# A change to a kernel

A Trainium2 kernel in raw Bass. Each change is traced through the code before it is run; then its result is given, and at the end why.

## The inputs

From the reference program:

~~~python
D_MODEL = 2048
BATCH = 1
SEQ = 256
DEPTH = 1
HEAD_DIM = 128
NSA_HEADS = 8
NSA_KV_GROUPS = 2
NSA_HEADS_PER_GROUP = NSA_HEADS // NSA_KV_GROUPS
NSA_WIDTH = NSA_HEADS * HEAD_DIM
NSA_KV = NSA_KV_GROUPS * HEAD_DIM
NSA_BRANCHES = 3
CMP_BLOCK = 32
CMP_STRIDE = 16
CMP_HIDDEN = 512
SEL_BLOCK = 64
N_SELECT = 16
WINDOW = 512
DIFF_HEADS = 4
DIFF_QK_DIM = 128
DIFF_V_DIM = 2 * DIFF_QK_DIM
DIFF_WIDTH = DIFF_HEADS * DIFF_V_DIM
MIX_WIDTH = NSA_WIDTH + DIFF_WIDTH
IN_SIZES = (NSA_WIDTH,
            NSA_KV, NSA_KV,
            NSA_KV, NSA_KV,
            NSA_KV, NSA_KV,
            NSA_HEADS * NSA_BRANCHES,
            NSA_WIDTH,
            2 * DIFF_HEADS * DIFF_QK_DIM,
            2 * DIFF_HEADS * DIFF_QK_DIM,
            DIFF_WIDTH,
            DIFF_WIDTH)
IN_WIDTH = sum(IN_SIZES)
Q_BLOCK = 128
ROPE_THETA = 10000.0
NORM_EPS = 1e-6
SUBLN_EPS = 1e-5
NEG_INF = -1e30
FORCE_SCORE = 1e9
kernel_name = 'hymba_nsa_diffattn_hybrid'
def setup_inputs(seed: int = 0) -> dict:
    key = jax.random.key(seed)
    ks = jax.random.split(key, 16)
    f32 = jnp.float32
    nrm = lambda k, shape, s: jax.random.normal(k, shape, f32) * s
    return {
        'x': nrm(ks[0], (BATCH, SEQ, D_MODEL), 1.0),
        'norm_w': 1.0 + nrm(ks[1], (DEPTH, D_MODEL), 0.01),
        'w_in': nrm(ks[2], (DEPTH, D_MODEL, IN_WIDTH), D_MODEL ** -0.5),
        'cmp_pos': nrm(ks[3], (DEPTH, CMP_BLOCK, HEAD_DIM), 0.1),
        'cmp_k_w1': nrm(ks[4], (DEPTH, CMP_BLOCK * HEAD_DIM, CMP_HIDDEN), (CMP_BLOCK * HEAD_DIM) ** -0.5),
        'cmp_k_w2': nrm(ks[5], (DEPTH, CMP_HIDDEN, HEAD_DIM), CMP_HIDDEN ** -0.5),
        'cmp_v_w1': nrm(ks[6], (DEPTH, CMP_BLOCK * HEAD_DIM, CMP_HIDDEN), (CMP_BLOCK * HEAD_DIM) ** -0.5),
        'cmp_v_w2': nrm(ks[7], (DEPTH, CMP_HIDDEN, HEAD_DIM), CMP_HIDDEN ** -0.5),
        'lam_q1': nrm(ks[8], (DEPTH, DIFF_QK_DIM), 0.1),
        'lam_k1': nrm(ks[9], (DEPTH, DIFF_QK_DIM), 0.1),
        'lam_q2': nrm(ks[10], (DEPTH, DIFF_QK_DIM), 0.1),
        'lam_k2': nrm(ks[11], (DEPTH, DIFF_QK_DIM), 0.1),
        'subln_w': 1.0 + nrm(ks[12], (DEPTH, DIFF_V_DIM), 0.01),
        'w_out': nrm(ks[13], (DEPTH, MIX_WIDTH, D_MODEL), MIX_WIDTH ** -0.5),
        'final_norm_w': 1.0 + nrm(ks[14], (D_MODEL,), 0.01),
    }
def setup_inputs(seed=0):
    import zlib
    import numpy as np
    out = dict(_drawn_inputs(seed))
    spreads = {}
    factors = {'norm_w': 8.0,
     'cmp_pos': 5.129,
     'lam_q1': 2.807,
     'lam_k1': 3.762,
     'lam_q2': 2.878,
     'subln_w': 8.0,
     'final_norm_w': 5.568}
    for name, (base, spread) in spreads.items():
        noise = np.random.default_rng([zlib.crc32(name.encode()), seed]).standard_normal(out[name].shape)
        drawn = base * np.exp(spread * noise) if base else spread * noise
        out[name] = __import__('jax').numpy.asarray(drawn.astype(out[name].dtype))
    for name, factor in factors.items():
        out[name] = (out[name] * factor).astype(out[name].dtype)
    return out
~~~

## The kernel

This version passes the check below. Parts that the changes do not touch are left out, as marked.

~~~python
from contextlib import ExitStack
import numpy as np
import concourse.bass as bass
from concourse import mybir
P = 128
D_MODEL, SEQ, HEAD = 2048, 256, 128
TT = SEQ // P
KT = D_MODEL // P
CH = 4
NB = 512
CMP_BLOCK, CMP_STRIDE, CMP_HIDDEN = 32, 16, 512
N_CMP = (SEQ - CMP_BLOCK) // CMP_STRIDE + 1
NC = 16
SCALE = float(HEAD) ** -0.5
NEG = -1e30
NORM_EPS, SUBLN_EPS = 1e-6, 1e-5
LAMBDA_INIT = 0.8 - 0.6
THETA = 10000.0
COLS = {}
_at = 0
for _n, _w in (("qa", 1024), ("kc", 256), ("vc", 256), ("ks", 256), ("vs", 256), ("kw", 256), ("vw", 256),
               ("gate", 24), ("za", 1024), ("qb", 1024), ("kb", 1024), ("vb", 1024), ("zb", 1024)):
    COLS[_n] = (_at, _w)
    _at += _w
IN_WIDTH = _at
N_GATE = 24
BLOCKS = [("kc", "vc"), ("ks", "kw"), ("vs", "vw"), ("qa", 0), ("qa", 1), ("qb", 0), ("kb", 0), ("qb", 1),
          ("kb", 1), ("vb", 0), ("vb", 1), ("za", 0), ("za", 1), ("zb", 0), ("zb", 1)]
N_IN = len(BLOCKS)
N_OUT = D_MODEL // NB
_in = [("in", b, j) for b in range(N_IN) for j in range(KT // CH)]
_cmp = [(w, 0, j) for w in ("ck", "cv") for j in range(CMP_BLOCK // CH)]
STREAM = _in[:9]
for _i in range(15):
    STREAM += [_in[9 + _i], _cmp[_i]]
STREAM += _cmp[15:] + _in[24:]
STREAM += [("out", n, j) for n in range(N_OUT) for j in range(KT // CH)]
N_CHUNKS = len(STREAM)
LAST = {s[:2]: c for c, s in enumerate(STREAM)}
ROPE = [0, 1, 3, 4, 5, 6, 7, 8]
HEADS_AT = {0: 7, 1: 9, 3: 23, 4: 31, 5: 42, 6: 46, 7: 50, 8: 54}
UNIT_AT = [40, 44, 48, 52, 56, 60]
N_UNITS = len(UNIT_AT)
N_A = 4
K_END, V_END = LAST["ck", 0], LAST["cv", 0]
W_PIECES = [(0, i, 1) for i in range(4)] + [(c, i, 2) for c in (1, 2, 3) for i in (0, 2)]
X_PIECES = [(0, 1), (1, 3), (4, 4), (8, 4), (12, 4)]
WARM_UP = 32
RAW, SPLIT = 4, 3
C_COS, C_SIN, C_ID, C_CADD, C_C01, C_SEL, C_HM, C_HALF = 0, 128, 256, 384, 416, 448, 480, 488
C_N = 492
def unit_a(u):
    return u // 2, 1 + u % 2
def program(nc, stream, w_gate, xT, x, norm_w, cmp_pos, ck_w2, cv_w2, lam, subln_w, final_w, consts, out):
    f32, f32r, bf16 = mybir.dt.float32, mybir.dt.float32r, mybir.dt.bfloat16
    ALU, ACT, AX = mybir.AluOpType, mybir.ActivationFunctionType, mybir.AxisListType
    with ExitStack() as ctx:
        base = (nc.sbuf_base + 31) // 32 * 32
        top = [base]
        def region(n):
            top[0] += n
            return top[0] - n
        def sb(name, shape, dt=f32, at=None):
            n = int(np.prod(shape[1:])) * (2 if dt == bf16 else 4)
            return nc.alloc_sbuf_tensor_at(name, shape, dt, offset=region((n + 31) // 32 * 32) if at is None else at)
# ... lines 66 to 69 left out
        wlo = sb("wlo", [P, SPLIT, CH * NB], f32r)
        r1, r2, r3 = region(32768), region(16384), region(8192)
        r_e, r_p = region(6144), region(6144)
        r_s = region(8192)
        stage = sb("stage", [P, TT, NB], at=r_s)
        stage2 = sb("stage2", [P, TT, NB], at=r_s + 4096)
        sq = sb("sq", [P, D_MODEL], at=r_s)
        const = sb("const", [P, C_N])
        const16 = sb("const16", [P, 2 * P], bf16)
        small = sb("small", [P, 64])
        gate = sb("gate", [P, TT, N_GATE])
        kcmpT = sb("kcmpT", [P, 2 * NC])
        nw = sb("nw", [P, KT])
        BLK = CMP_BLOCK * 64 + 64
# ... lines 84 to 97 left out
        ce = sb("ce", [P, TT, 8, NC], at=r1 + 24576 + 6144)
# ... lines 99 to 120 left out
        ident = const[:, C_ID:C_ID + 128]
# ... lines 122 to 136 left out
        def bank(name, n=1):
            return ctx.enter_context(nc.psum_tensor(name, [P, n, NB] if n > 1 else [P, NB], f32))
        acc = [bank(f"acc{i}") for i in range(3)]
        S = bank("S", 3)
        O = bank("O", 2)
        def acc_bank(n):
            return S[:, 0, :] if n == 3 else acc[n if n < 3 else (n - 4) % 3][:, :]
        def last_use(n):
            return None if n < 4 else n - 4 if n < 7 else n - 3
        def sem(name):
            return ctx.enter_context(nc.semaphore(name))
# ... lines 148 to 152 left out
        nw_in, x_in, const_in, subw_in, fw_in, w2_in, gw_in, lam_in = (
            sem(n) for n in ("nw_in", "x_in", "const_in", "subw_in", "fw_in", "w2_in", "gw_in", "lam_in"))
        h_hi, h_lo = sem("h_hi"), sem("h_lo")
        first_hi, first_lo = sem("first_hi"), sem("first_lo")
        x_squared, rstd_steps, tables = sem("x_squared"), sem("rstd_steps"), sem("tables")
        acc_done = sem("acc_done")
        acc_read = {"v": sem("acc_read_v"), "s": sem("acc_read_s")}
        rope_ready = sem("rope_ready")
        heads_turned, heads_taken = sem("heads_turned"), sem("heads_taken")
        mask_ready = sem("mask_ready")
        blk_zero, blk_sum, blk_hi, blk_lo = sem("blk_zero"), sem("blk_sum"), sem("blk_hi"), sem("blk_lo")
        hid_done, hid_taken, hid_turned, hid_act = (sem(n) for n in ("hid_done", "hid_taken", "hid_turned", "hid_act"))
        cmp_out, kcmp_ready, vbd_ready = sem("cmp_out"), sem("kcmp_ready"), sem("vbd_ready")
        gw_hi, gw_lo, g_done, g_taken, g_turned, g_exp, gates_ready = (
            sem(n) for n in ("gw_hi", "gw_lo", "g_done", "g_taken", "g_turned", "g_exp", "gates_ready"))
# ... lines 168 to 175 left out
        z_ready, zb_ready, z_turned, mix_f, mix_hi, mix_lo = (
            sem(n) for n in ("z_ready", "zb_ready", "z_turned", "mix_f", "mix_hi", "mix_lo"))
# ... lines 178 to 180 left out
        READERS = {b: "v" for b in range(N_IN + N_OUT)}
        READERS.update({0: "vs", 2: "s", 9: "s", 10: "s", 11: "s", 12: "s", 13: "s", 14: "s"})
        def reads(engine, uses):
            return sum(engine in READERS[n // TT] for n in range(uses))
        def block_of(c):
            kind, b, _ = STREAM[c]
            return b if kind == "in" else N_IN + b
        def ends(c):
            return c in LAST.values()
        def wait_used(eng, c):
            if c in (LAST["ck", 0], LAST["cv", 0]):
                eng.wait_ge(hid_done, 1 + (STREAM[c][0] == "cv"))
            elif ends(c):
                eng.wait_ge(acc_done, TT * (block_of(c) + 1))
            else:
                eng.wait_ge(chunk_used, sum(not ends(i) for i in range(c + 1)))
        def firsts(c, k):
            return sum(c2 < c or (c2 == c and k2 <= k) for c2, k2, n in W_PIECES if k2 + n < CH)
# ... lines 199 to 233 left out
            def link(ins):
                link.n += 1
                ins.then_inc(pstep, 1)
                pool.wait_ge(pstep, link.n)
# ... lines 238 to 254 left out
            def rope_sum(b):
                w = 2 * HEAD if b == 0 else NB
                for t in range(TT):
                    pool.wait_ge(acc_read["v"], reads("v", TT * b + t + 1))
                    pool.tensor_tensor(stage[:, t, 0:w], stage[:, t, 0:w], stage2[:, t, 0:w], ALU.add)\
                        .then_inc(rope_ready, 1)
            def head_norm(u):
                k = u - N_A
                f = (1.0 - LAMBDA_INIT) ** -2
                pool.wait_ge(ob_squared, 4 * (k + 1))
                if k:
                    pool.wait_ge(ob_ready, 4 * k)
                link(pool.tensor_scalar(rsb, ssb, f / (2 * HEAD), SUBLN_EPS * f, ALU.mult, ALU.add))
                pool.tensor_tensor(rsb, rsb, half, ALU.pow).then_inc(ob_rstd, 1)
# ... lines 269 to 283 left out
        def _(act):
            act.dma_start(nw[:, :], norm_w).then_inc(nw_in, 16)
            def split_hi(c):
                act.wait_ge(raw_in[c % RAW], 16 * (c // RAW))
                wait_used(act, c - SPLIT)
                act.activation(whi[:, c % SPLIT, :], raw[:, c % RAW, :], ACT.Copy).then_inc(hi_ready, 1)
            def split_hi_piece(i):
                c, k, n = W_PIECES[i]
                act.wait_ge(w_in[i], 16)
                if c >= SPLIT and k == 0:
                    wait_used(act, c - SPLIT)
                act.activation(whi[:, c % SPLIT, k * NB:(k + n) * NB], raw[:, c, k * NB:(k + n) * NB], ACT.Copy)\
                    .then_inc(hi_ready if k + n == CH else first_hi, 1)
            def h_hi_piece(k):
                act.activation(hT[0][:, k, :], xTs[:, k, :], ACT.Copy, scale=nw[:, k:k + 1]).then_inc(h_hi, 1)
            def start(c):
                for k in range(CH * c, CH * (c + 1)):
                    for p, (k0, _) in enumerate(X_PIECES):
                        if k == k0:
                            act.wait_ge(xT_in[p], 16)
                    h_hi_piece(k)
                    for i, (c2, k2, _) in enumerate(W_PIECES):
                        if CH * c2 + k2 == k:
                            split_hi_piece(i)
            def use_done(b, t):
                act.wait_ge(acc_done, TT * b + t + 1)
                return acc_bank(TT * b + t)
            def take_vc():
                for t in range(TT):
                    a = use_done(0, t)
                    act.activation(stage[:, t, NB // 2:NB], a[:, NB // 2:NB], ACT.Copy, scale=rstd[:, t:t + 1])\
                        .then_inc(acc_read["s"], 1)
            def take_v(b, t):
                a = use_done(b, t)
                dst = va[:, t, :] if b == 2 else vb[:, t, (b - 9) * NB:(b - 8) * NB]
                act.activation(dst, a[:, :], ACT.Copy, scale=rstd[:, t:t + 1]).then_inc(acc_read["s"], 1)
            def take_heads(b):
                n = ROPE.index(b)
                dst = {0: kvcT[:, :, :], 1: kaT[:, :, :], 3: qaT[:, 0:4, :], 4: qaT[:, 4:8, :], 5: qbT[:, 0:4, :],
                       6: kbT[:, 0:4, :], 7: qbT[:, 4:8, :], 8: kbT[:, 4:8, :]}[b]
                for t in range(TT):
                    act.wait_ge(heads_turned, TT * n + t + 1)
                    act.activation(dst[:, :, t * P:(t + 1) * P], S[:, 1 + t, :].rearrange("p (h q) -> p h q", h=4),
                                   ACT.Copy, scale=SCALE if b in (3, 4, 5, 7) else 1.0).then_inc(heads_taken, 1)
            def take_hid(k):
                act.wait_ge(hid_done, k + 1)
                if k:
                    act.wait_ge(hid_turned, k)
                act.activation(hid[:, :], O[0:64, k, :], ACT.Copy).then_inc(hid_taken, 1)
            def silu_hid(k):
                act.wait_ge(hid_turned, k + 1)
                src = O[:, 0, 0:4 * 2 * NC].rearrange("p (k g n) -> p k g n", k=4, g=2)
                if k == 0:
                    act.activation(hidT[:, :, :], O[:, 0, 0:4 * 2 * NC].rearrange("p (k n) -> p k n", k=4), ACT.Silu)\
                        .then_inc(hid_act, 1)
                else:
                    for g in range(2):
                        act.activation(hidT8[:, :, 4 * g:4 * g + 4, :],
                                       src[:, :, g:g + 1, :].to_broadcast([P, 4, 4, NC]), ACT.Silu).then_inc(hid_act, 1)
            def exps(u):
                for t in range(TT):
                    act.wait_ge(max_ready, TT * u + t + 1)
                    for i in range(4):
                        src = S[:, 0, i * P:(i + 1) * P] if t == 0 else \
                            S[:, 1 + i // 2, (i % 2) * SEQ:(i % 2 + 1) * SEQ]
                        act.activation((e0 if t == 0 else e1)[:, i, :], src, ACT.Exp,
                                       bias=nmax[:, 4 * t + i:4 * t + i + 1],
                                       accum_out=sums[:, 4 * t + i:4 * t + i + 1]).then_inc(exp_done, 1)
            def take_pT(u):
                w = NB if u < N_A else NB // 2
                if u:
                    act.wait_ge(pv_done, TT * u)
                for k in range(3):
                    act.wait_ge(probs_turned, 3 * u + k + 1)
                    act.activation(pT[:, k, 0:w], S[:, k, 0:w], ACT.Copy).then_inc(pT_ready, 1)
            def take_oa(g):
                for t in range(TT):
                    act.wait_ge(pv_done, TT * (2 * g + 1) + t + 1)
                    act.activation(oaT[:, t, 4 * g:4 * g + 4, :], O[:, t, :].rearrange("p (h q) -> p h q", h=4),
                                   ACT.Copy).then_inc(o_taken, 1)
            def square_ob(u):
                for t in range(TT):
                    act.wait_ge(pv_done, TT * u + t + 1)
                    for h in range(2):
                        j = 2 * t + h
                        if u > N_A and j == 0:
                            act.wait_ge(ob_squared, 4 * (u - N_A))
                            act.wait_ge(ob_rstd, u - N_A)
                        act.activation(junk[:, t, h * SEQ:(h + 1) * SEQ], O[:, t, h * SEQ:(h + 1) * SEQ], ACT.Square,
                                       accum_out=ssb[:, j:j + 1]).then_inc(ob_squared, 1)
            def silu_z(b, t):
                k = b - 11
                a = use_done(b, t)
                if k:
                    act.wait_ge(z_turned, TT * (k - 1) + t + 1)
                act.activation(stage[:, t, :], a[:, :], ACT.Silu, scale=rstd[:, t:t + 1])\
                    .then_inc(acc_read["s"], 1)
            def mix_hi_part(b):
                k = b - 11
                for t in range(TT):
                    d = mixT[k // 2][0][:, 4 * (k % 2):4 * (k % 2) + 4, t * P:(t + 1) * P]
                    if k < 2:
                        act.wait_ge(mix_f, TT * k + t + 1)
                        src = stage2[:, t, :]
                    else:
                        act.wait_ge(z_turned, TT * k + t + 1)
                        src = S[:, t, :]
                    act.activation(d, src.rearrange("p (h q) -> p h q", h=4), ACT.Copy).then_inc(mix_hi, 1)
            def square_y(n, t):
                act.wait_ge(acc_read["v"], reads("v", TT * (N_IN + n) + t + 1))
                if n:
                    act.wait_ge(y_squared, TT * (n - 1) + t + 1)
                else:
                    act.wait_ge(ob_squared, 8)
                act.activation(junk[:, t, :], x_nat[:, t, n * NB:(n + 1) * NB], ACT.Square,
                               accum_out=ssy[:, 4 * t + n:4 * t + n + 1]).then_inc(y_squared, 1)
            act.wait_ge(nw_in, 16)
            start(0)
            act.dma_start(const[:, :], consts).then_inc(const_in, 16)
            act.dma_start(posT[:, :], cmp_pos).then_inc(const_in, 16)
            start(1)
            def take(c, t):
                for b in (2, 9, 10):
                    if c == LAST["in", b]:
                        take_v(b, t)
                for b in range(11, N_IN):
                    if c == LAST["in", b]:
                        silu_z(b, t)
            for c in range(N_CHUNKS):
# ... lines 413 to 425 left out
                    for t in range(TT):
                        if t:
                            act.wait_ge(x_squared, t)
                        act.activation(sq[:, :], x_nat[:, t, :], ACT.Square, accum_out=ssq[:, t:t + 1])\
                            .then_inc(x_squared, 1)
                if c == 6:
                    act.wait_ge(rstd_steps, 2)
                    take_vc()
                if c == 8:
                    take_heads(0)
                if c == 9:
                    for k, w in enumerate(("ck", "cv")):
                        act.wait_ge(blk_sum, k + 1)
                        act.activation(blk[w][:, 0:CMP_BLOCK * 64].rearrange("p (l s n) -> p l s n", l=CMP_BLOCK, s=2)[:, :, 0, :],
                                       blkf[w][:, :, :, :].rearrange("p l g n -> p l (g n)"), ACT.Copy).then_inc(blk_hi, 1)
                if c == 9:
                    act.wait_ge(gw_in, 16)
                    act.wait_ge(blk_zero, 5)
                    act.activation(gw[:, 0:KT * 64].rearrange("p (k j) -> p k j", k=KT)[:, :, 0:N_GATE], gwf[:, :, :],
                                   ACT.Copy).then_inc(gw_hi, 1)
                if c == 10:
                    take_heads(1)
                if c == 12:
                    act.wait_ge(g_done, 1)
                    act.activation(gT[:, :], S[0:64, 0, 0:SEQ], ACT.Copy).then_inc(g_taken, 1)
                if c == 13:
                    act.wait_ge(g_turned, 1)
                    for t in range(TT):
                        act.activation(gate[:, t, :], S[:, 1, 32 * t:32 * t + N_GATE], ACT.Exp, scale=nrstd[:, t:t + 1])\
                            .then_inc(g_exp, 1)
                    act.wait_ge(lam_sums, 1)
                    act.activation(lamd, lamd, ACT.Exp).then_inc(lam_exp, 1)
                for b in (3, 4, 5, 6, 7, 8):
                    if c == HEADS_AT[b] + 1:
                        take_heads(b)
                if c == K_END + 1:
                    take_hid(0)
                if c == K_END + 2:
                    silu_hid(0)
                if c == K_END + 4:
                    act.wait_ge(cmp_out, 1)
                    act.activation(kcmpT[:, :], O[:, 0, P:P + 2 * NC], ACT.Copy).then_inc(kcmp_ready, 1)
                if c == 40:
                    take_hid(1)
                if c == 41:
                    silu_hid(1)
                if c == 44:
                    act.wait_ge(cs_shift, 1)
                    act.activation(ce[:, :, :, :], cs[:, :, :, :], ACT.Exp).then_inc(ce_done, 1)
                if c == HEADS_AT[6] + 1:
                    act.wait_ge(pc_turned, 1)
# ... lines 477 to 491 left out
                    act.wait_ge(pv_done, TT * N_A)
                    act.dma_start(subw[:, :], subln_w.partition_broadcast(P)).then_inc(subw_in, 16)
                if c == 66:
                    act.wait_ge(pv_done, TT * N_UNITS)
                    act.dma_start(fw[:, :], final_w.partition_broadcast(P)).then_inc(fw_in, 16)
                for b in range(11, N_IN):
                    if c == LAST["in", b] + (2 if b == 14 else 3):
                        mix_hi_part(b)
                for n in range(N_OUT - 1):
                    if c == LAST["out", n] + 2:
                        for t in range(TT):
                            square_y(n, t)
                take(c, 0)
            for t in range(TT):
                square_y(N_OUT - 1, t)
                act.wait_ge(y_rstd, t + 1)
                act.wait_ge(yw_ready, TT * (N_OUT - 2) + t + 1)
                act.activation(x_nat[:, t, 0:NB], x_nat[:, t, 0:NB], ACT.Copy, scale=rsy[:, t:t + 1]).then_inc(y_out_s, 1)
        @block.vector
        def _(dve):
            def link(ins):
                link.n += 1
                ins.then_inc(vstep, 1)
                dve.wait_ge(vstep, link.n)
            link.n = 0
            def split_lo(c):
                dve.wait_ge(hi_ready, c + 1)
                dve.tensor_tensor(wlo[:, c % SPLIT, :], raw[:, c % RAW, :], whi[:, c % SPLIT, :].bitcast(f32), ALU.subtract)\
                    .then_inc(lo_ready, 1)
            def start(c):
                for k in range(CH * c, CH * (c + 1)):
                    dve.wait_ge(h_hi, k + 1)
                    dve.scalar_tensor_tensor(hT[1][:, k, :], xTs[:, k, :], nw[:, k:k + 1], hT[0][:, k, :].bitcast(f32),
                                             ALU.mult, ALU.subtract).then_inc(h_lo, 1)
                    for i, (c2, k2, n) in enumerate(W_PIECES):
                        if CH * c2 + k2 == k:
# ... lines 528 to 533 left out
                            dve.tensor_tensor(wlo[:, c % SPLIT, at], raw[:, c, at], whi[:, c % SPLIT, at].bitcast(f32),
                                              ALU.subtract).then_inc(lo_ready if last else first_lo, 1)
            def use_done(b, t):
                dve.wait_ge(acc_done, TT * b + t + 1)
                return acc_bank(TT * b + t)
            def rope(b, t):
# ... lines 540 to 543 left out
                if n:
                    dve.wait_ge(heads_turned, TT * (n - 1) + t + 1)
                else:
                    dve.wait_ge(acc_read["s"], t + 1)
                a4 = a[:, 0:w].rearrange("p (h s d) -> p h s d", h=nh, s=2)
                s4 = stage2[:, t, 0:w].rearrange("p (h s d) -> p h s d", h=nh, s=2)
# ... lines 550 to 553 left out
                dve.scalar_tensor_tensor(s4[:, :, 0, :], a4[:, :, 1, :], -1.0, s3, ALU.mult, ALU.mult)
                dve.tensor_tensor(s4[:, :, 1, :], a4[:, :, 0, :], s3, ALU.mult)\
                    .then_inc(acc_read["v"], 1)
            def maxes(u):
                for t in range(TT):
                    dve.wait_ge(scores_done, TT * u + t + 1)
                    src = S[:, 0, :].rearrange("p (m k) -> p m k", m=4) if t == 0 else \
                        S[:, 1:3, :].rearrange("p b (m k) -> p (b m) k", m=2)
                    last = src[:, :, t * P:(t + 1) * P]
                    link(dve.tensor_tensor(last, last, mask16.unsqueeze(1).to_broadcast([P, 4, P]), ALU.add))
                    dve.tensor_reduce(nmax[:, 4 * t:4 * t + 4], src, AX.X, ALU.max, negate=True).then_inc(max_ready, 1)
            def weights(u):
                g, br = unit_a(u)
                dve.wait_ge(exp_done, 8 * (u + 1))
                link(dve.reciprocal(coef, sums))
                link(dve.tensor_tensor(coef.rearrange("p (t h) -> p t h", t=TT), coef.rearrange("p (t h) -> p t h", t=TT),
                                       gate[:, :, :].rearrange("p t (h b) -> p t h b", b=3)[:, :, 4 * g:4 * g + 4, br],
                                       ALU.mult))
                for t in range(TT):
                    e = e0 if t == 0 else e1
                    for i in range(4):
                        dve.tensor_scalar(e[:, i, :], e[:, i, :], coef[:, 4 * t + i:4 * t + i + 1], None, ALU.mult)\
                            .then_inc(probs_ready, 1)
# ... lines 577 to 589 left out
            def take_ob(u):
                k = u - N_A
                dve.wait_ge(subw_in, 16)
                dve.wait_ge(ob_rstd, k + 1)
                for t in range(TT):
                    for h in range(2):
                        j = 2 * t + h
                        dve.scalar_tensor_tensor(ob[:, t, (2 * k + h) * SEQ:(2 * k + h + 1) * SEQ],
                                                 O[:, t, h * SEQ:(h + 1) * SEQ], rsb[:, j:j + 1], subw[:, :],
                                                 ALU.mult, ALU.mult).then_inc(ob_ready, 1)
            def gate_ob(b):
                k = b - 13
                dve.wait_ge(ob_ready, 8)
                for t in range(TT):
                    dve.wait_ge(acc_read["s"], reads("s", TT * b + t + 1))
                    dve.tensor_tensor(stage[:, t, :], stage[:, t, :], ob[:, t, k * NB:(k + 1) * NB], ALU.mult)\
                        .then_inc(zb_ready, 1)
            def mix_a(b):
                k = b - 11
                for t in range(TT):
                    dve.wait_ge(z_turned, TT * k + t + 1)
                    if k:
                        dve.wait_ge(mix_hi, TT * (k - 1) + t + 1)
                    dve.wait_ge(o_taken, TT * (k + 1))
                    dve.tensor_tensor(stage2[:, t, :].rearrange("p (h q) -> p h q", h=4),
                                      oaT[:, t, 4 * k:4 * k + 4, :], S[:, t, :].rearrange("p (h q) -> p h q", h=4),
                                      ALU.mult).then_inc(mix_f, 1)
            def mix_lo_part(b):
                k = b - 11
                for t in range(TT):
                    hi, lo = (m[:, 4 * (k % 2):4 * (k % 2) + 4, t * P:(t + 1) * P] for m in mixT[k // 2])
                    src = stage2[:, t, :] if k < 2 else S[:, t, :]
                    dve.wait_ge(mix_hi, TT * k + t + 1)
                    dve.tensor_tensor(lo, src.rearrange("p (h q) -> p h q", h=4), hi.bitcast(f32), ALU.subtract)\
                        .then_inc(mix_lo, 1)
            def residual(n, t):
                a = use_done(N_IN + n, t)
                y = x_nat[:, t, n * NB:(n + 1) * NB]
                dve.tensor_tensor(y, a[:, :], y, ALU.add).then_inc(acc_read["v"], 1)
            def take(c, t):
                for b in ROPE[1:]:
                    if c == LAST["in", b]:
                        rope(b, t)
                for n in range(N_OUT - 1):
                    if c == LAST["out", n]:
                        residual(n, t)
            start(0)
            start(1)
            for c in range(N_CHUNKS):
# ... lines 639 to 643 left out
                if c == 6:
                    dve.wait_ge(rstd_steps, 2)
                    dve.wait_ge(const_in, 32)
                    for t in range(TT):
                        for tab in (cos, sin):
# ... lines 649 to 653 left out
                if c == 8:
# ... lines 655 to 662 left out
                    for k, w in enumerate(("ck", "cv")):
                        dve.wait_ge(blk_hi, k + 1)
                        b4 = blk[w][:, 0:CMP_BLOCK * 64].rearrange("p (l s n) -> p l s n", l=CMP_BLOCK, s=2)
                        dve.tensor_tensor(b4[:, :, 1, :], blkf[w][:, :, :, :].rearrange("p l g n -> p l (g n)"),
                                          b4[:, :, 0, :].bitcast(f32), ALU.subtract).then_inc(blk_lo, 1)
                if c == 10:
                    g3 = gw[:, 0:KT * 64].rearrange("p (k j) -> p k j", k=KT)
# ... lines 670 to 711 left out
                        maxes(u)
                    if c == UNIT_AT[u] + 2:
                        (weights if u < N_A else weights_b)(u)
                for u in range(N_A, N_UNITS):
                    if c == UNIT_AT[u] + 5:
                        take_ob(u)
                for b in (11, 12):
                    if c == LAST["in", b] + 3:
                        mix_a(b)
                        mix_lo_part(b)
                for b in (13, 14):
                    if c == LAST["in", b] + 1:
                        gate_ob(b)
                    if c == LAST["in", b] + (2 if b == 14 else 3):
                        mix_lo_part(b)
                take(c, 0)
            n = N_OUT - 1
            dve.wait_ge(fw_in, 16)
            for t in range(TT):
                residual(n, t)
# ... lines 732 to 742 left out
        def _(pe):
            turned = {"heads": 0, "units": 0, "pT": 0}
            def products(c, tiles=range(TT)):
# ... lines 746 to 752 left out
                if kind == "out":
                    pe.wait_ge(mix_hi, TT * (j + 1))
                    pe.wait_ge(mix_lo, TT * (j + 1))
                for t in tiles:
                    n = TT * b + t
                    if j == 0 and last_use(n) is not None:
                        for e in READERS[last_use(n) // TT]:
                            pe.wait_ge(acc_read[e], reads(e, last_use(n) + 1))
                    for i in range(CH):
                        k = CH * j + i
# ... lines 763 to 810 left out
            def banks_free():
                if turned["heads"]:
                    pe.wait_ge(heads_taken, turned["heads"])
                if turned["units"]:
                    pe.wait_ge(exp_done, 8 * turned["units"])
                if turned["pT"]:
                    pe.wait_ge(pT_ready, 3 * turned["pT"])
            def turn_heads(b):
                n = ROPE.index(b)
                banks_free()
                if b == 0:
                    pe.wait_ge(const_in, 32)
                for t in range(TT):
                    pe.wait_ge(rope_ready, TT * n + t + 1)
                    if b == 0:
                        pe.wait_ge(acc_read["s"], t + 1)
                    for h in range(4):
                        last = pe.transpose(S[:, 1 + t, h * P:(h + 1) * P], stage[:, t, h * P:(h + 1) * P], ident)
                    last.then_inc(heads_turned, 1)
                turned["heads"] = TT * (n + 1)
            def gate_products():
                pe.wait_ge(gw_lo, 1)
                pe.wait_ge(acc_read["v"], reads("v", 4))
                n = 0
                for k in range(KT):
                    for h in hT:
                        last = pe.matmul(S[:, 0, 0:SEQ], gw[:, k * 64:k * 64 + P], h[:, k, :], start=n == 0, stop=n == 2 * KT - 1)
                        n += 1
                last.then_inc(g_done, 1)
            def turn_gates():
                pe.wait_ge(g_taken, 1)
                banks_free()
                for t in range(TT):
                    last = pe.matmul(S[:, 1, 32 * t:32 * t + N_GATE], gT[:, t * P:(t + 1) * P], sel[:, 0:N_GATE],
                                     start=True, stop=True)
                last.then_inc(g_turned, 1)
            def turn_hid(k):
                pe.wait_ge(hid_taken, k + 1)
                if k:
                    pe.wait_ge(kcmp_ready, 1)
                for j in range(4):
                    last = pe.matmul(O[:, 0, j * 32:(j + 1) * 32], hid[:, j * P:(j + 1) * P], sel, start=True, stop=True)
                last.then_inc(hid_turned, 1)
            def cmp_keys():
                pe.wait_ge(hid_act, 1)
                pe.wait_ge(w2_in, 32)
                for j in range(4):
                    last = pe.matmul(O[:, 0, P:P + 2 * NC], w2["ck"][:, j, :], hidT[:, j, :], start=j == 0, stop=j == 3)
                last.then_inc(cmp_out, 1)
            def cmp_values():
                pe.wait_ge(hid_act, 3)
                for j in range(4):
                    last = pe.matmul(O[:, 0, P:2 * P], hidT8[:, j, :, :].rearrange("p h n -> p (h n)"), w2["cv"][:, j, :],
                                     start=j == 0, stop=j == 3)
                last.then_inc(cmp_out, 1)
            def cmp_scores():
                banks_free()
                pe.wait_ge(kcmp_ready, 1)
                for t in range(TT):
                    for h in range(8):
                        last = pe.matmul(S[:, 0, (8 * t + h) * NC:(8 * t + h + 1) * NC], qaT[:, h, t * P:(t + 1) * P],
                                         kcmpT[:, (h // 4) * NC:(h // 4 + 1) * NC], start=True, stop=True)
                last.then_inc(cs_done, 1)
            def turn_cmp():
                banks_free()
                pe.wait_ge(pc_ready, 1)
                for t in range(TT):
                    last = pe.transpose(S[:, 0, t * P:(t + 1) * P], ce[:, t, :, :].rearrange("p h n -> p (h n)"), ident)
                last.then_inc(pc_turned, 1)
            def scores(u):
                if u < N_A:
                    g, br = unit_a(u)
                    maps = [(qaT[:, 4 * g + i, :], kaT[:, 2 * (br - 1) + g, :]) for i in range(4)]
                else:
                    maps = [(qbT[:, 4 * m + 2 * (u - N_A) + h, :], kbT[:, 4 * m + 2 * (u - N_A) + h, :])
                            for m in range(2) for h in range(2)]
                banks_free()
                for t in range(TT):
                    w = (t + 1) * P
                    for i, (q, k) in enumerate(maps):
                        dst = S[:, 0, i * P:(i + 1) * P] if t == 0 else S[:, 1 + i // 2, (i % 2) * SEQ:(i % 2 + 1) * SEQ]
                        last = pe.matmul(dst, q[:, t * P:(t + 1) * P], k[:, 0:w], start=True, stop=True)
                    last.then_inc(scores_done, 1)
                turned["units"] = u + 1
            def turn_probs(u):
# ... lines 896 to 901 left out
                before = sum(8 if v < N_A else 4 for v in range(u))
                for k, (t, kt) in enumerate(((0, 0), (1, 0), (1, 1))):
                    n = 4 if a else 2
                    pe.wait_ge(probs_ready, before + n * (t + 1))
                    e = e0 if t == 0 else e1
                    for i in range(n):
                        last = pe.transpose(S[:, k, i * P:(i + 1) * P], e[:, i, kt * P:(kt + 1) * P], ident)
                    last.then_inc(probs_turned, 1)
                turned["pT"] = u + 1
            def pv_a(u):
                g, br = unit_a(u)
                first, lastu = u % 2 == 0, u % 2 == 1
                if u == 0:
                    pe.wait_ge(vbd_ready, 1)
                if u == 2:
                    pe.wait_ge(o_taken, TT)
                for t in range(TT):
                    for kt in range(t + 1):
                        pe.wait_ge(pT_ready, 3 * u + t + kt + 1)
                        last = pe.matmul(O[:, t, :], va[:, kt, (2 * (br - 1) + g) * P:(2 * (br - 1) + g + 1) * P],
                                         pT[:, t + kt, :], start=first and kt == 0, stop=False)
                    if lastu:
                        pe.wait_ge(pcT_ready, 1)
                        for i in range(4):
                            last = pe.matmul(O[:, t, i * P:(i + 1) * P], vbd[:, 4 * g + i, :], pcT[:, t, :],
                                             start=False, stop=i == 3)
                    last.then_inc(pv_done, 1)
            def pv_b(u):
                k = u - N_A
                if k == 0:
                    pe.wait_ge(o_taken, 2 * TT)
                    pe.wait_ge(acc_read["s"], reads("s", TT * 10))
                else:
                    pe.wait_ge(ob_ready, 4 * k)
                    pe.wait_ge(acc_read["s"], reads("s", TT * 11))
                for t in range(TT):
                    pe.wait_ge(pT_ready, 3 * u + (1 if t == 0 else 3))
# ... lines 939 to 944 left out
            def turn_z(b):
                k = b - 11
                banks_free()
                if k:
                    pe.wait_ge(mix_f, TT * min(k, 2))
                if k == 3:
                    pe.wait_ge(mix_hi, TT * k)
                    pe.wait_ge(mix_lo, TT * k)
                for t in range(TT):
                    if k < 2:
                        pe.wait_ge(acc_read["s"], reads("s", TT * b + t + 1))
                    else:
                        pe.wait_ge(zb_ready, TT * (k - 2) + t + 1)
                    for h in range(4):
                        last = pe.transpose(S[:, t, h * P:(h + 1) * P], stage[:, t, h * P:(h + 1) * P], ident)
                    last.then_inc(z_turned, 1)
            pe.wait_ge(mask_ready, 3)
            for i in range(WARM_UP):
                pe.matmul(acc_bank(0)[:, 0:P], ident16, mask16, start=True, stop=True)
            for c in range(N_CHUNKS - SPLIT):
                (products_cmp if STREAM[c][0] in ("ck", "cv") else products)(c)
                if c == 11:
# ... lines 967 to 986 left out
                    if c == UNIT_AT[u] + 4:
                        (pv_a if u < N_A else pv_b)(u)
                for u in range(N_UNITS):
                    if c == UNIT_AT[u]:
                        scores(u)
                for b in range(11, N_IN):
                    if c == LAST["in", b] + (1 if b == 14 else 2):
                        turn_z(b)
            for t in range(TT):
                for c in range(N_CHUNKS - SPLIT, N_CHUNKS):
                    products(c, (t,))
def _tables():
    f = np.float32
# ... lines 1000 to 1011 left out
    c[0:64, C_SEL:C_SEL + 32] = np.tile(np.eye(32, dtype=f), (2, 1))
# ... lines 1013 to 1015 left out
def kernel(x, norm_w, w_in, cmp_pos, cmp_k_w1, cmp_k_w2, cmp_v_w1, cmp_v_w2, lam_q1, lam_k1, lam_q2, lam_k2,
# ... lines 1017 to 1020 left out
    x, w_in, w_out = a(x)[0], a(w_in)[0], a(w_out)[0]
    def cols(name, part=None):
        at, w = COLS[name]
        return w_in[:, at:at + w] if part is None else w_in[:, at + part * NB:at + (part + 1) * NB]
    def chunks(w):
        return w.reshape(-1, CH, P, NB).transpose(0, 2, 1, 3).reshape(-1, P, CH * NB)
# ... lines 1027 to 1046 left out
    args = [nc.dram_tensor(n, v.shape, mybir.dt.from_np(v.dtype), kind="ExternalInput").ap() for n, v in arrays.items()]
    res = nc.dram_tensor("result", (SEQ, D_MODEL), mybir.dt.float32, kind="ExternalOutput").ap()
# ... lines 1049 to 1052 left out
~~~

## The check

Each version is built for the chip and then run in the instruction-level simulator with its race detector on. The run must end, and the outputs must be finite and agree with the reference within bounds. A version can fail by a data race, a semaphore race, a deadlock, NaN or inf, wrong values, a read of memory that it has not written, or a refusal by the build. The simulator fills memory that was never written with NaN and refuses most reads of bytes that still belong to an earlier tile. The race detector takes semaphore waits and drains, with what follows from them, as order. Queue order serves between TensorE's matmuls and transposes, except in the row-tile case below; on another engine it does not order a compute instruction's write after an earlier compute instruction's read, whatever the distance. It also counts as data races, when nothing orders them, two engines on one PSUM bank and 32-partition quadrant, reads included; two matmuls from different row tiles of one tiling mode into one bank and quadrant; and two Pool instructions in which different Q7 cores both read or both write the same 16 partitions, the cores being counted from each operand's start partition. A wait on an engine's compute instruction covers its earlier compute instructions. Most reads of SBUF or PSUM bytes last written under another tensor's name are refused, padding included.

## Change 1, to the kernel above

~~~diff
--- before.py
+++ after.py
@@ -38,7 +38,8 @@
 N_CHUNKS = len(STREAM)
 LAST = {s[:2]: c for c, s in enumerate(STREAM)}
 ROPE = [0, 1, 3, 4, 5, 6, 7, 8]
-HEADS_AT = {0: 7, 1: 9, 3: 23, 4: 31, 5: 42, 6: 46, 7: 50, 8: 54}
+HEADS_AT = {0: 7, 1: 9, 3: 24, 4: 32, 5: 42, 6: 46, 7: 50, 8: 54}
+SPLIT_TURNS = [3, 4, 5, 6, 7, 8, 11, 12, 13, 14]
 UNIT_AT = [40, 44, 48, 52, 56, 60]
 N_UNITS = len(UNIT_AT)
 N_A = 4
@@ -73,8 +74,12 @@
         r_s = region(8192)
         stage = sb("stage", [P, TT, NB], at=r_s)
         stage2 = sb("stage2", [P, TT, NB], at=r_s + 4096)
+        stage_hi = sb("stage_hi", [P, TT, NB], f32r, at=r_s + 4096)
+        stage_lo = sb("stage_lo", [P, TT, NB], f32r, at=r_s)
         sq = sb("sq", [P, D_MODEL], at=r_s)
-        const = sb("const", [P, C_N])
+        r_c = region((4 * C_N + 31) // 32 * 32)
+        const = sb("const", [P, C_N], at=r_c)
+        identr = sb("identr", [P, P], f32r, at=r_c + 4 * C_ID)
         const16 = sb("const16", [P, 2 * P], bf16)
         small = sb("small", [P, 64])
         gate = sb("gate", [P, TT, N_GATE])
@@ -158,6 +163,7 @@
         acc_done = sem("acc_done")
         acc_read = {"v": sem("acc_read_v"), "s": sem("acc_read_s")}
         rope_ready = sem("rope_ready")
+        identr_ready, turn_hi, turn_lo = sem("identr_ready"), sem("turn_hi"), sem("turn_lo")
         heads_turned, heads_taken = sem("heads_turned"), sem("heads_taken")
         mask_ready = sem("mask_ready")
         blk_zero, blk_sum, blk_hi, blk_lo = sem("blk_zero"), sem("blk_sum"), sem("blk_hi"), sem("blk_lo")
@@ -378,6 +384,20 @@
                     act.wait_ge(z_turned, TT * (k - 1) + t + 1)
                 act.activation(stage[:, t, :], a[:, :], ACT.Silu, scale=rstd[:, t:t + 1])\
                     .then_inc(acc_read["s"], 1)
+            def turn_hi_part(b):
+                n = SPLIT_TURNS.index(b)
+                for t in range(TT):
+                    if b in ROPE:
+                        act.wait_ge(rope_ready, TT * ROPE.index(b) + t + 1)
+                    elif b < 13:
+                        act.wait_ge(acc_read["s"], reads("s", TT * b + t + 1))
+                    else:
+                        act.wait_ge(zb_ready, TT * (b - 13) + t + 1)
+                    if b == 11:
+                        act.wait_ge(heads_turned, TT * len(ROPE))
+                    if b in (12, 13):
+                        act.wait_ge(mix_lo, TT * (b - 11))
+                    act.activation(stage_hi[:, t, :], stage[:, t, :], ACT.Copy).then_inc(turn_hi, 1)
             def mix_hi_part(b):
                 k = b - 11
                 for t in range(TT):
@@ -429,6 +449,8 @@
                         act.activation(sq[:, :], x_nat[:, t, :], ACT.Square, accum_out=ssq[:, t:t + 1])\
                             .then_inc(x_squared, 1)
                 if c == 6:
+                    act.wait_ge(const_in, 32)
+                    act.activation(identr[:, :], ident, ACT.Copy).then_inc(identr_ready, 1)
                     act.wait_ge(rstd_steps, 2)
                     take_vc()
                 if c == 8:
@@ -456,6 +478,8 @@
                     act.wait_ge(lam_sums, 1)
                     act.activation(lamd, lamd, ACT.Exp).then_inc(lam_exp, 1)
                 for b in (3, 4, 5, 6, 7, 8):
+                    if c == HEADS_AT[b] - 1:
+                        turn_hi_part(b)
                     if c == HEADS_AT[b] + 1:
                         take_heads(b)
                 if c == K_END + 1:
@@ -495,7 +519,9 @@
                     act.wait_ge(pv_done, TT * N_UNITS)
                     act.dma_start(fw[:, :], final_w.partition_broadcast(P)).then_inc(fw_in, 16)
                 for b in range(11, N_IN):
-                    if c == LAST["in", b] + (2 if b == 14 else 3):
+                    if c == LAST["in", b] + 1:
+                        turn_hi_part(b)
+                    if c == LAST["in", b] + 3:
                         mix_hi_part(b)
                 for n in range(N_OUT - 1):
                     if c == LAST["out", n] + 2:
@@ -557,6 +583,7 @@
             def maxes(u):
                 for t in range(TT):
                     dve.wait_ge(scores_done, TT * u + t + 1)
+                    dve.wait_ge(mask_ready, 3)
                     src = S[:, 0, :].rearrange("p (m k) -> p m k", m=4) if t == 0 else \
                         S[:, 1:3, :].rearrange("p b (m k) -> p (b m) k", m=2)
                     last = src[:, :, t * P:(t + 1) * P]
@@ -614,6 +641,12 @@
                     dve.tensor_tensor(stage2[:, t, :].rearrange("p (h q) -> p h q", h=4),
                                       oaT[:, t, 4 * k:4 * k + 4, :], S[:, t, :].rearrange("p (h q) -> p h q", h=4),
                                       ALU.mult).then_inc(mix_f, 1)
+            def turn_lo_part(b):
+                n = SPLIT_TURNS.index(b)
+                for t in range(TT):
+                    dve.wait_ge(turn_hi, TT * n + t + 1)
+                    dve.tensor_tensor(stage_lo[:, t, :], stage[:, t, :], stage_hi[:, t, :].bitcast(f32), ALU.subtract)\
+                        .then_inc(turn_lo, 1)
             def mix_lo_part(b):
                 k = b - 11
                 for t in range(TT):
@@ -715,14 +748,17 @@
                 for u in range(N_A, N_UNITS):
                     if c == UNIT_AT[u] + 5:
                         take_ob(u)
-                for b in (11, 12):
+                for b in (3, 4, 5, 6, 7, 8):
+                    if c == HEADS_AT[b] - 1:
+                        turn_lo_part(b)
+                for b in range(11, N_IN):
+                    if c == LAST["in", b] + 1:
+                        if b >= 13:
+                            gate_ob(b)
+                        turn_lo_part(b)
                     if c == LAST["in", b] + 3:
-                        mix_a(b)
-                        mix_lo_part(b)
-                for b in (13, 14):
-                    if c == LAST["in", b] + 1:
-                        gate_ob(b)
-                    if c == LAST["in", b] + (2 if b == 14 else 3):
+                        if b < 13:
+                            mix_a(b)
                         mix_lo_part(b)
                 take(c, 0)
             n = N_OUT - 1
@@ -815,17 +851,27 @@
                     pe.wait_ge(exp_done, 8 * turned["units"])
                 if turned["pT"]:
                     pe.wait_ge(pT_ready, 3 * turned["pT"])
+            def turn_tile(b, t, dst):
+                pe.wait_ge(turn_lo, TT * SPLIT_TURNS.index(b) + t + 1)
+                for h in range(4):
+                    for part in (stage_hi, stage_lo):
+                        last = pe.matmul(dst[:, h * P:(h + 1) * P], part[:, t, h * P:(h + 1) * P], identr[:, :],
+                                         start=part is stage_hi, stop=part is stage_lo)
+                return last
             def turn_heads(b):
                 n = ROPE.index(b)
                 banks_free()
                 if b == 0:
-                    pe.wait_ge(const_in, 32)
-                for t in range(TT):
-                    pe.wait_ge(rope_ready, TT * n + t + 1)
+                    pe.wait_ge(identr_ready, 1)
+                for t in range(TT):
                     if b == 0:
                         pe.wait_ge(acc_read["s"], t + 1)
-                    for h in range(4):
-                        last = pe.transpose(S[:, 1 + t, h * P:(h + 1) * P], stage[:, t, h * P:(h + 1) * P], ident)
+                    if b in SPLIT_TURNS:
+                        last = turn_tile(b, t, S[:, 1 + t, :])
+                    else:
+                        pe.wait_ge(rope_ready, TT * n + t + 1)
+                        for h in range(4):
+                            last = pe.transpose(S[:, 1 + t, h * P:(h + 1) * P], stage[:, t, h * P:(h + 1) * P], ident)
                     last.then_inc(heads_turned, 1)
                 turned["heads"] = TT * (n + 1)
             def gate_products():
@@ -951,13 +997,7 @@
                     pe.wait_ge(mix_hi, TT * k)
                     pe.wait_ge(mix_lo, TT * k)
                 for t in range(TT):
-                    if k < 2:
-                        pe.wait_ge(acc_read["s"], reads("s", TT * b + t + 1))
-                    else:
-                        pe.wait_ge(zb_ready, TT * (k - 2) + t + 1)
-                    for h in range(4):
-                        last = pe.transpose(S[:, t, h * P:(h + 1) * P], stage[:, t, h * P:(h + 1) * P], ident)
-                    last.then_inc(z_turned, 1)
+                    turn_tile(b, t, S[:, t, :]).then_inc(z_turned, 1)
             pe.wait_ge(mask_ready, 3)
             for i in range(WARM_UP):
                 pe.matmul(acc_bank(0)[:, 0:P], ident16, mask16, start=True, stop=True)
@@ -990,7 +1030,7 @@
                     if c == UNIT_AT[u]:
                         scores(u)
                 for b in range(11, N_IN):
-                    if c == LAST["in", b] + (1 if b == 14 else 2):
+                    if c == LAST["in", b] + 2:
                         turn_z(b)
             for t in range(TT):
                 for c in range(N_CHUNKS - SPLIT, N_CHUNKS):
~~~

### Trace

1. The diff, hunk by hunk.
- `HEADS_AT` moves block 3 from 23 to 24 and block 4 from 31 to 32. `SPLIT_TURNS` is new.
- `stage_hi` is placed on the bytes of `stage2`, `stage_lo` on those of `stage`. `const` now sits at a named offset `r_c`, and `identr` at `r_c + 4 * C_ID`.
- Three semaphores are added: `identr_ready`, `turn_hi`, `turn_lo`.
- ACT gains `turn_hi_part`, a copy into `identr` at c == 6, and calls at `HEADS_AT[b] - 1` and `LAST + 1`. `mix_hi_part(14)` moves to `LAST + 3`.
- DVE gains a `mask_ready` wait in `maxes`, `turn_lo_part`, and regrouped calls of `gate_ob`, `mix_a` and `mix_lo_part`.
- PE gains `turn_tile`. `turn_heads` and `turn_z` use it, and `turn_z(14)` moves to `LAST + 2`.

2. Layout. `const` held 4 * 492 = 1968 bytes, rounded to 1984; `region((4 * C_N + 31) // 32 * 32)` gives 1984 too, so nothing grows. `identr` takes `r_c` + 1024 to + 1536, exactly `const[:, 256:384]`. `stage_hi` and `stage_lo` are 4096 bytes each over equal regions. Space and bounds close on these sums.

3. Chunk positions. In-chunk 9+i stands at 9+2i up to i = 14. Block 3 ends with in-chunk 15 at c = 21, block 4 at 29, block 5 at 37. `K_END` is 24 and `V_END` 39. From in-chunk 24 at c = 40, blocks 6, 7, 8 end at 43, 47, 51, then 9 to 14 at 55, 59, 63, 67, 71, 75. For block 3 the rope runs at 21, the split at 23, the turn at 24 and `take_heads` at 25. For block 8 the turn is at 54, the split at 53 and the take at 55. All are later than their producers.

4. Can the split of a head tile race? First trip, b = 3, t = 0: ACT waits `rope_ready` >= 2*2+1 = 5. That covers Pool's read of `stage2` and its write of `stage`, so the write of `stage_hi` is ordered. DVE waits `turn_hi` >= 1, then reads `stage` and writes `stage_lo` on the same elements. PE waits `turn_lo` >= 1. The next `rope` waits `heads_turned`, behind PE's reads, before rewriting `stage2`. The line `dve.wait_ge(heads_turned, TT * (n - 1) + t + 1)` closes this. Names: `stage_hi` is written by ACT and `stage_lo` by DVE before PE reads each. Part of `rope` is left out.

5. The z blocks. For b = 11, ACT waits `heads_turned` >= 16 and `acc_read["s"]`. `mix_a(11)` overwrites `stage2` only after `z_turned`, when PE has read `stage_hi`. For b = 12 the write of `stage_hi` lands on `stage2`, last read by ACT's `mix_hi_part(11)` and DVE's `mix_lo_part(11)`. `act.wait_ge(mix_lo, 2)` covers both, because DVE waited on `mix_hi` before each subtract. For b = 13 the wait is `mix_lo` >= 4. For b = 14 there is none, but `zb_ready` >= 3 follows `silu_z(14)`, which waited `z_turned` >= 5; tile by tile, PE has finished with block 13's `stage_hi`. `turn_hi` reaches 20 and so does `turn_lo`; the last waits are 19 and 20. No gap here.

6. Removed waits. `turn_z` drops its waits on `acc_read["s"]` and `zb_ready`. `turn_lo` stands behind `turn_hi`, which carries the same waits on ACT. `turn_heads` drops `const_in` at b = 0 for `identr_ready`, whose instruction follows `act.wait_ge(const_in, 32)` on ACT, so arrival of `const` is still implied.

7. Does the later `turn_z(14)` stop the out products? Out block 0 spans c = 76 to 79. PE calls `turn_z(14)` at 77, after chunk 77, whose j = 1 needs `mix_hi` and `mix_lo` >= 4. Chunk 79 needs 8, given by ACT and DVE at c = 78. `turn_z(14)` waits `mix_hi` >= 6 and `mix_lo` >= 6, given at c = 74, and `turn_lo` from DVE at c = 76. `split_hi(79)` would need chunk 76 used, which PE passes before 77. No cycle appears in the printed lines.

8. Operands of `turn_tile`. `part[:, t, h * P:(h + 1) * P]` is stationary and f32r; `identr` is moving and f32r, N = 128. The product is part.T @ I, the transpose, in one 512-byte piece of a bank. Each hi matmul with `start` is followed at once by its lo with `start=False`, before the next piece starts. The Trainium skill's PSUM page says a first matmul clears the written-bits of the whole bank, not the data, so the next h's start harms no finished piece. The hi plus lo sum is correct.

9. `identr` itself. ACT at c == 6 runs `act.activation(identr[:, :], ident, ACT.Copy)` with `ident = const[:, C_ID:C_ID + 128]`. This reads bytes last written by the DMA under `const`; that read is legal. The instruction then writes the same bytes under the name `identr`. Ones and zeros keep their values in f32r, so the numbers do not change. Is anything still reading those bytes as `const`?

10. Yes. `SPLIT_TURNS` begins at 3, so `turn_heads(0)` at c = 7 takes the else branch: `pe.transpose(S[:, 1 + t, h * P:(h + 1) * P], stage[:, t, h * P:(h + 1) * P], ident)`. `pe.wait_ge(identr_ready, 1)` stands before it, so on every schedule ACT's write has completed when PE reads `const[:, 256:384]`. Those bytes were last written under `identr`, another tensor's name. The check refuses such a read. No printed line rewrites `const` afterwards or takes `ident` from `identr`; the diff leaves the definition of `ident` untouched.

11. The same read recurs in `turn_heads(1)`, `turn_cmp` (`ce[...]`, `ident`) and `turn_probs` (`e[:, i, ...]`, `ident`). The other columns of `const`, such as `sel` and the tables, lie outside 256 to 384 and stay legal.

12. Could another fault come earlier? Warm-up uses `ident16` and `mask16`, from `const16`, so no early PE read of `ident` is printed that could race ACT's write. The new `mask_ready` wait in `maxes` repeats a value PE already waits for. The omitted lines cannot be judged, but none is needed for the finding.

13. Weighing. Ordering of `stage`, `stage2`, `stage_hi` and `stage_lo` holds, and the turns give the right sums. The fault is the in-place identity: `identr` takes over the bytes, and `ident` is still read through `const`. It is certain on every schedule and first met at `turn_heads(0)`. The forecast is a refused read of bytes holding another tensor's data.

Verdict before the run: it reads memory that it has not written, or goes out of bounds (chance of passing: 6 in 100).

### Result

The version read memory that it had not written, or went out of bounds.

~~~text
RuntimeError: Attempt to read data for sbuf tensor const_60 (id: 17) accessed memory that's potentially conflicting with
  - identr_61 (line 66, 
~~~

## Why change 1 failed

Another version passed the same check. Against the failing version:

~~~diff
--- before.py
+++ after.py
@@ -871,7 +871,8 @@
                     else:
                         pe.wait_ge(rope_ready, TT * n + t + 1)
                         for h in range(4):
-                            last = pe.transpose(S[:, 1 + t, h * P:(h + 1) * P], stage[:, t, h * P:(h + 1) * P], ident)
+                            last = pe.transpose(S[:, 1 + t, h * P:(h + 1) * P], stage[:, t, h * P:(h + 1) * P],
+                                                identr[:, :].bitcast(f32))
                     last.then_inc(heads_turned, 1)
                 turned["heads"] = TT * (n + 1)
             def gate_products():
@@ -921,7 +922,8 @@
                 banks_free()
                 pe.wait_ge(pc_ready, 1)
                 for t in range(TT):
-                    last = pe.transpose(S[:, 0, t * P:(t + 1) * P], ce[:, t, :, :].rearrange("p h n -> p (h n)"), ident)
+                    last = pe.transpose(S[:, 0, t * P:(t + 1) * P], ce[:, t, :, :].rearrange("p h n -> p (h n)"),
+                                        identr[:, :].bitcast(f32))
                 last.then_inc(pc_turned, 1)
             def scores(u):
                 if u < N_A:
@@ -951,7 +953,8 @@
                     pe.wait_ge(probs_ready, before + n * (t + 1))
                     e = e0 if t == 0 else e1
                     for i in range(n):
-                        last = pe.transpose(S[:, k, i * P:(i + 1) * P], e[:, i, kt * P:(kt + 1) * P], ident)
+                        last = pe.transpose(S[:, k, i * P:(i + 1) * P], e[:, i, kt * P:(kt + 1) * P],
+                                            identr[:, :].bitcast(f32))
                     last.then_inc(probs_turned, 1)
                 turned["pT"] = u + 1
             def pv_a(u):
~~~

The change puts `identr = sb("identr", [P, P], f32r, at=r_c + 4 * C_ID)` on bytes 1024 to 1536 of `const`, which are exactly the columns `ident = const[:, C_ID:C_ID + 128]`. At c == 6 `act.activation(identr[:, :], ident, ACT.Copy)` rewrites those bytes under the new name. `turn_heads(0)` waits `identr_ready`, then takes its else branch, because 0 is not in `SPLIT_TURNS`, and transposes with `ident`. That reads `const` where `identr` was the last writer, which the check's stated rule refuses. The message names both tensors but not the reading instruction; `turn_heads(0)` is likely the one.

The repair passes `identr[:, :].bitcast(f32)` in `turn_heads`, `turn_cmp` and `turn_probs`, the three printed PE reads of `ident` that follow the copy. It reads the same bytes under the name that wrote them, so it satisfies the check without changing address, order or data.

By the code, only the checker objects: the copy is ordered before the read by `identr_ready`, and both names give the same bytes, so a chip would read the same identity (not run). In the kernel before the change no printed tensor lay over `ident`, so these reads were legal.

The trace in hindsight. Step 10 decided it, resting on the overlap worked out in steps 2 and 9: `ident` is still read through `const` after `identr` took its bytes. The message confirms the pair of names, and the repair touches the reads listed in steps 10 and 11. The call at c = 7 stands in left-out lines, so that `turn_heads(0)` is the first reader is likely, not shown. Step 9's "Ones and zeros" rests on the partly left-out `_tables`, and step 12's "from `const16`" on unprinted definitions. The passing version keeps the regrouped splits and turns, so its pass supports steps 3 to 8 for the simulator only.

To carry over, in full: when a change lays a new tensor name over part of an existing one and writes it in place, list every later read through the old name over those bytes that comes before the old name rewrites them: this check refuses most of them, even when the order is sound and the bytes are the same.
